# A change to a kernel

A Trainium2 kernel in raw Bass. Each change is traced through the code before it is run; then its result is given, and at the end why.

## The inputs

From the reference program:

~~~python
D_MODEL = 1024
BATCH = 1
SEQ = 512
DEPTH = 1
DEC_BATCH = 8
DEC_SEQ = 16
PAST_LEN = 512
CHUNK = 64
Q_BLOCK = 128
GDN_HEADS = 4
GDN_DK = 128
GDN_DV = 128
CONV_W = 4
DIFF_HEADS = 4
DIFF_DK = 64
DIFF_DV = 128
ROT_DIM = DIFF_DK // 4
ROPE_THETA = 500000.0
D_FF = 2816
EPS = 1e-6
GDN_QK = GDN_HEADS * GDN_DK
GDN_V = GDN_HEADS * GDN_DV
CONV_CH = 2 * GDN_QK + GDN_V
DIFF_QK = DIFF_HEADS * 2 * DIFF_DK
DIFF_V = DIFF_HEADS * DIFF_DV
MIX_WIDTH = GDN_V + DIFF_V
IN_SPLITS = [CONV_CH,
             CONV_CH + GDN_HEADS,
             CONV_CH + 2 * GDN_HEADS,
             CONV_CH + 2 * GDN_HEADS + GDN_V,
             CONV_CH + 2 * GDN_HEADS + GDN_V + DIFF_QK,
             CONV_CH + 2 * GDN_HEADS + GDN_V + 2 * DIFF_QK]
IN_COLS = IN_SPLITS[-1] + DIFF_V
kernel_name = 'hymba_gdn_diffattn_macaron_stream_step'
_drawn_inputs = setup_inputs
def setup_inputs(seed: int = 0) -> dict:
    key = jax.random.key(seed)
    ks = jax.random.split(key, 32)
    nrm = lambda i, shape, s: jax.random.normal(ks[i], shape, jnp.float32) * s
    dt = jnp.exp(jax.random.uniform(ks[9], (DEPTH, GDN_HEADS), jnp.float32, math.log(1e-3), math.log(1e-1)))
    return {
        'x_prompt': nrm(0, (BATCH, SEQ, D_MODEL), 1.0),
        'x_sample': nrm(1, (DEC_BATCH, DEC_SEQ, D_MODEL), 1.0),
        'cache_k': nrm(2, (DEPTH, DEC_BATCH, PAST_LEN, DIFF_HEADS, 2, DIFF_DK), 1.0),
        'cache_v': nrm(3, (DEPTH, DEC_BATCH, PAST_LEN, DIFF_HEADS, DIFF_DV), 1.0),
        'state_gdn': nrm(4, (DEPTH, DEC_BATCH, GDN_HEADS, GDN_DK, GDN_DV), 1.0),
        'state_conv': nrm(5, (DEPTH, DEC_BATCH, CONV_W - 1, CONV_CH), 1.0),
        'ffn1_norm': 1.0 + nrm(6, (DEPTH, D_MODEL), 0.02),
        'ffn1_w_gu': nrm(7, (DEPTH, D_MODEL, 2 * D_FF), D_MODEL ** -0.5),
        'ffn1_w_down': nrm(8, (DEPTH, D_FF, D_MODEL), D_FF ** -0.5),
        'mix_norm': 1.0 + nrm(10, (DEPTH, D_MODEL), 0.02),
        'w_in': nrm(11, (DEPTH, D_MODEL, IN_COLS), D_MODEL ** -0.5),
        'conv_w': nrm(12, (DEPTH, CONV_W, CONV_CH), CONV_W ** -0.5),
        'a_log': jnp.log(jax.random.uniform(ks[13], (DEPTH, GDN_HEADS), jnp.float32, 1.0, 16.0)),
        'dt_bias': dt + jnp.log(-jnp.expm1(-dt)),
        'gdn_out_norm': 1.0 + nrm(14, (DEPTH, GDN_DV), 0.02),
        'q_norm': 1.0 + nrm(15, (DEPTH, DIFF_DK), 0.02),
        'k_norm': 1.0 + nrm(16, (DEPTH, DIFF_DK), 0.02),
        'lambda_q': nrm(17, (DEPTH, 2, DIFF_DK), 0.1),
        'lambda_k': nrm(18, (DEPTH, 2, DIFF_DK), 0.1),
        'diff_out_norm': 1.0 + nrm(19, (DEPTH, DIFF_DV), 0.02),
        'w_out': nrm(20, (DEPTH, MIX_WIDTH, D_MODEL), MIX_WIDTH ** -0.5),
        'ffn2_norm': 1.0 + nrm(21, (DEPTH, D_MODEL), 0.02),
        'ffn2_w_gu': nrm(22, (DEPTH, D_MODEL, 2 * D_FF), D_MODEL ** -0.5),
        'ffn2_w_down': nrm(23, (DEPTH, D_FF, D_MODEL), D_FF ** -0.5),
    }
def setup_inputs(seed=0):
    import zlib
    import numpy as np
    out = dict(_drawn_inputs(seed))
    spreads = {}
    factors = {'ffn1_norm': 4.52,
     'gdn_out_norm': 8.0,
     'q_norm': 6.048,
     'lambda_q': 2.824,
     'lambda_k': 3.833,
     'diff_out_norm': 6.214,
     'ffn2_norm': 8.0}
    for name, (base, spread) in spreads.items():
        noise = np.random.default_rng([zlib.crc32(name.encode()), seed]).standard_normal(out[name].shape)
        drawn = base * np.exp(spread * noise) if base else spread * noise
        out[name] = __import__('jax').numpy.asarray(drawn.astype(out[name].dtype))
    for name, factor in factors.items():
        out[name] = (out[name] * factor).astype(out[name].dtype)
    return out
~~~

## The kernel

This version passes the check below. Parts that the changes do not touch are left out, as marked.

~~~python
import math
from contextlib import ExitStack
import numpy as np
import concourse.bass as bass
from concourse import mybir
F32 = mybir.dt.float32
F32R = mybir.dt.float32r
ALU = mybir.AluOpType
ACT = mybir.ActivationFunctionType
AX = mybir.AxisListType
P = 128
D = 1024
KT = D // P
PROMPT = 512
STREAMS, STEP = 8, 16
TOK = PROMPT + STREAMS * STEP
TT = TOK // P
FF = 2816
FT = FF // P
HALF = TOK // 2
EPS = 1e-6
BANK = 512
# ... lines 23 to 25 left out
HEADS = 4
DK = 64
MAPS = 2
CONV_T = 12
BA_COL, Z_COL = 1536, 1544
PAST = 512
LAM_INIT = 0.8 - 0.6 * math.exp(0.0)
NEG = -1e30
LEVELS = [1, 2, 4, 8, 16, 32, 64]
def const_layout():
# ... lines 36 to 38 left out
    at, out = 0, {}
# ... lines 40 to 43 left out
CONST, CONST_COLS = const_layout()
def constants():
    c = np.zeros((P, CONST_COLS), np.float32)
    def put(name, a):
        at, w = CONST[name]
        c[:, at:at + w] = a
# ... lines 50 to 70 left out
class Region:
    def __init__(self, nc, start, end):
        self.nc, self.at, self.end = nc, start, end
    def put(self, name, shape, dtype=F32):
        size = 4 * int(np.prod(shape[1:]))
        size = (size + 31) // 32 * 32
        assert self.at + size <= self.end, (name, self.at + size - self.end)
        t = self.nc.alloc_sbuf_tensor_at(name, shape, dtype, offset=self.at)
        self.at += size
        return t
def raw(t):
    return t.bitcast(F32)
def build(nc, io):
    ctx = ExitStack()
    sem = lambda name: ctx.enter_context(nc.semaphore(name))
    with ctx:
        keep = Region(nc, ARENA, ARENA_END)
        x_tok = keep.put("x_tok", [P, TT, D])
# ... lines 89 to 99 left out
        def const(name):
            at, w = CONST[name]
            return consts[:, at:at + w]
        ident = const("ident")
        F0 = keep.at
        ffn_mem = Region(nc, F0, ARENA_END)
        aT = ffn_mem.put("aT", [P, FT, TOK])
        ring_at = ffn_mem.at
        raw_gu = ffn_mem.put("raw_gu", [P, 2, 2, KT, P])
        gu_hi = ffn_mem.put("gu_hi", [P, 2, 2, KT, P], F32R)
        gu_lo = ffn_mem.put("gu_lo", [P, 2, 2, KT, P], F32R)
        silu_gate = ffn_mem.put("silu_gate", [P, 2, TOK])
        ring_end = ffn_mem.at
        CH = [(0, 2), (2, 6), (6, 14), (14, 22)]
        wd = [[None] * 4, [None] * 4]
        wd[0][0] = ffn_mem.put("wd00", [P, 2, BANK])
        wd[0][1] = ffn_mem.put("wd01", [P, 4, BANK])
        over_h = Region(nc, h_at, h_end)
        wd[0][2] = over_h.put("wd02", [P, 8, BANK])
# ... lines 119 to 130 stand in the diff
        psum = [psum_all[:, i, :] for i in range(8)]
        s_const = sem("const_loaded")
        s_x = sem("x_loaded")
# ... lines 134 to 140 left out
        norm_sems = {n: sem(f"norm_{w}") for n, w in dict(
# ... lines 142 to 146 left out
            hi="hi",
            lo="lo").items()}
# ... lines 149 to 156 left out
        ffn_sems = {n: sem(f"ffn_{w}") for n, w in dict(
            hi="gate_up_hi", lo="gate_up_lo",
            mm="gate_up_product",
            silu="silu",
# ... lines 161 to 165 left out
        FFN_STEPS = dict(hi=2 * FT, lo=2 * FT, mm=2 * FT, silu=2 * FT, a=2 * FT, dhi=4 * FT,
                         dlo=4 * FT, dmm=2 * (FT - 1), out=2 * TT, res=2 * TT)
        gu_loaded = [sem(f"ffn_gate_up_loaded{i}") for i in range(2)]
        down_loaded = [[sem(f"ffn_down_loaded{h}{c}") for c in range(4)] for h in range(2)]
        class Ffn:
            def __init__(self, r, norm):
                self.n = norm
                self.w = [Count(q, 16 * FT * r) for q in gu_loaded]
                self.wd = [[Count(q, 16 * r) for q in qs] for qs in down_loaded]
                (self.hi, self.lo, self.mm, self.silu, self.a, self.dhi, self.dlo, self.dmm,
# ... lines 176 to 182 stand in the diff
                    act.wait_ge(*s.sq(t))
                nc.scalar.activation(sq_junk[:], x_tok[:, t, :], ACT.Square,
# ... lines 185 to 190 stand in the diff
                t, half = n // 2, n % 2
                act.wait_ge(*s.tr(n + 1))
# ... lines 193 to 199 stand in the diff
            dve.wait_ge(*s.var(1))
            nc.vector.reciprocal(stats[:, 1, :], stats[:, 3, :]).then_inc(s.var.sem, 1)
            dve.wait_ge(*s.rstd(1))
            def scale(t):
                if t >= 2:
                    dve.wait_ge(*s.tr(2 * (t - 1)))
                nc.vector.scalar_tensor_tensor(x_norm[:, t % 2, :], x_tok[:, t, :],
                                               stats[:, 2, t:t + 1], gain[:], ALU.mult,
                                               ALU.mult).then_inc(s.xn.sem, 1)
            scale(0)
# ... lines 210 to 215 stand in the diff
                for half in range(2):
                    n = 2 * t + half
                    dve.wait_ge(*s.hi(n + 1))
                    cols = (slice(None), slice(4 * half, 4 * half + 4), slice(t * P, (t + 1) * P))
                    nc.vector.tensor_tensor(
                        hT_lo[cols], psum[n % 4].rearrange("p (k c) -> p k c", k=4),
                        raw(hT_hi[cols]), ALU.subtract).then_inc(s.lo.sem, 1)
        def norm_pe(pe, s, src=lambda t, c: x_norm[:, t % 2, c:c + P], ready=None):
            for n in range(2 * TT):
# ... lines 225 to 229 left out
                if n >= 4:
                    pe.wait_ge(*s.lo(n - 3))
# ... lines 232 to 236 left out
        def bank_pair(which, slot):
            b = 4 * slot + 2 * which
# ... lines 239 to 246 stand in the diff
                                 gu[:, :, bass.ds(which * FF + j * P, P)]).then_inc(s.w[slot].sem, 16)
            load(0, 0)
            load(1, 1)
            dn = w_down.rearrange("(k p) c -> p k c", p=P)
            def load_down(half, c):
# ... lines 252 to 257 stand in the diff
                    sp.wait_ge(*s.lo(2 * (j + slot) - 2))
                    load(j + slot, slot)
            load_down(0, 0)
            load_down(0, 1)
            sp.wait_ge(*s.mm(2 * FT))
            load_down(0, 2)
            load_down(0, 3)
            load_down(1, 0)
# ... lines 266 to 312 stand in the diff
                                act.wait_ge(*s.dmm(FT - 1))
                            else:
# ... lines 315 to 317 left out
                    with act.Fori(a // 2, b // 2) as pair:
                        j = 2 * pair
                        for slot in range(2):
# ... lines 321 to 332 stand in the diff
                for part in range(2):
                    dve.wait_ge(*s.silu(2 * j + part + 1))
# ... lines 335 to 350 stand in the diff
                dve.wait_ge(*s.dhi(n + 1))
                nc.vector.tensor_tensor(a_lo[:, slot, :], aT[:, j, :], raw(a_hi[:, slot, :]),
                                        ALU.subtract).then_inc(s.dlo.sem, 1)
# ... lines 354 to 361 stand in the diff
                            down_split(half, c, j + slot, slot)
                    if half == 1 and c == 0:
# ... lines 364 to 367 left out
        def residual(dve, s, half, t):
            dve.wait_ge(*s.out(half * TT + t + 1))
            cols = x_tok[:, t, half * BANK:(half + 1) * BANK]
            nc.vector.scalar_tensor_tensor(cols, psum[(half * TT + t) % 8], 0.5, cols,
                                           ALU.mult, ALU.add).then_inc(s.res.sem, 1)
# ... lines 373 to 377 left out
        def ffn_pe(pe, s):
            def gate_up(j, slot):
                for which in range(2):
                    for k in range(KT):
                        for part in range(2):
                            tok = slice(part * HALF, (part + 1) * HALF)
# ... lines 384 to 386 left out
                    last.then_inc(s.mm.sem, 1)
            pe.wait_ge(*s.n.lo(2 * TT))
            for slot in range(2):
                pe.wait_ge(*s.lo(2 * slot + 2))
                gate_up(slot, slot)
            with pe.Fori(1, FT // 2) as pair:
                j = 2 * pair
                for slot in range(2):
                    pe.wait_ge(*s.lo(2 * (j + slot) + 2))
                    pe.wait_ge(*s.a(2 * (j + slot) - 2))
                    gate_up(j + slot, slot)
# ... lines 398 to 403 stand in the diff
                    last = three(psum[(half * TT + t) % 8], a_hi[:, slot, tok],
                                 a_lo[:, slot, tok], wd_hi[:, slot, :], wd_lo[:, slot, :],
                                 start, stop)
# ... lines 407 to 413 stand in the diff
                with pe.Fori(1, FT // 2 - 1) as pair:
                    j = 2 * pair
                    for slot in range(2):
                        down(half, j + slot, slot, False, False).then_inc(s.dmm.sem, 1)
                down(half, FT - 2, 0, False, False).then_inc(s.dmm.sem, 1)
# ... lines 419 to 430 left out
        gates = small.put("gates", [P, 20, TT, HEADS])
# ... lines 432 to 438 left out
        k_at = mixm.at
        k_tok = mixm.put("k_tok", [P, TT, BANK])
        v_at = mixm.at
        v_tok = mixm.put("v_tok", [P, TT, BANK])
        tok_at = mixm.at
        tok = mixm.put("tok", [P, TT, CONV_T, P])
        c_at = mixm.at
        cT = mixm.put("cT", [P, CONV_T, TOK])
        c_end = d_at = mixm.at
# ... lines 448 to 450 left out
        d_end = mixm.at
# ... lines 452 to 480 left out
        a1 = Region(nc, h_at, h_end)
# ... lines 482 to 484 left out
        KTc = a1.put("KTc", [P, HEADS, PAST])
        pc = a1.put("pc", [P, BANK])
        a2 = Region(nc, d_at, d_end)
# ... lines 488 to 494 stand in the diff
        Cm = nc.alloc_sbuf_tensor_at("Cm", [P, P], F32, offset=p_at + 3072)
# ... lines 496 to 507 stand in the diff
            conv_hi conv_lo conv_product conv_padded conv_sum conv_silu tail_transposed tail_rows
            tail_stored baT_copied ba_tr ba_copied
# ... lines 510 to 517 left out
            kt_mm kt_copied ssc_mm s_nmax s_probs s_comb sp_mm sp_copied spv_mm
            od_chain od_act od_done wo_hi wo_lo wo_step wo_res
            """.split()}
# ... lines 521 to 527 stand in the diff
        w_in = io["w_in"][0].rearrange("(k p) c -> p k c", p=P)
        w_out = io["w_out"][0].rearrange("(k p) c -> p k c", p=P)
        V = nc.vector
        def link(eng, s, n, ins):
            ins.then_inc(N[s], 1)
            eng.wait_ge(N[s], n)
        def bc(ap, n):
            return ap.unsqueeze(2).broadcast_to([ap.shape[0], ap.shape[1], n])
# ... lines 536 to 586 left out
        def conv_act(act):
            def split(j, slot):
                act.wait_ge(s_cvw[slot], 8 * (j - slot) + 16)
                nc.scalar.activation(cv_hi[:, slot], raw_cv[:, slot], ACT.Copy)\
                    .then_inc(N["conv_hi"], 1)
# ... lines 592 to 600 left out
            def silu(j):
                act.wait_ge(N["conv_sum"], 11 * j + 11)
                nc.scalar.activation(cT[:, j, :], cT[:, j, :], ACT.Silu).then_inc(N["conv_silu"], 1)
# ... lines 604 to 629 left out
        def streams(x):
            return x[:, 515:667].rearrange("p (b s) -> p b s", s=19)
        def conv_dve(dve):
# ... lines 633 to 637 left out
            def split(j, slot):
                dve.wait_ge(N["conv_hi"], j + 1)
                V.tensor_tensor(cv_lo[:, slot], raw_cv[:, slot], raw(cv_hi[:, slot]), ALU.subtract)\
                    .then_inc(N["conv_lo"], 1)
# ... lines 642 to 716 left out
        def group_act(act):
            def split(n):
                act.wait_ge(s_gw[n // 4 % 2], 16 * (n // 8 + 1))
                if n >= 2:
                    act.wait_ge(N["group_step"], n - 1)
                nc.scalar.activation(b_hi[:, n % 2], raw_b[:, n // 4 % 2, n % 4], ACT.Copy)\
                    .then_inc(N["group_hi"], 1)
# ... lines 724 to 754 left out
        def evac(act, i, t):
# ... lines 756 to 760 left out
            dst = (q_tok, k_tok, v_tok, z)[i][:, t, :]
            nc.scalar.activation(dst, psum[t], ACT.Silu if i == 3 else ACT.Copy)\
                .then_inc(N["group_evac"], 1)
        def group_dve(dve):
            def split(n):
                dve.wait_ge(N["group_hi"], n + 1)
                V.tensor_tensor(b_lo[:, n % 2], raw_b[:, n // 4 % 2, n % 4],
                                raw(b_hi[:, n % 2]), ALU.subtract).then_inc(N["group_lo"], 1)
# ... lines 769 to 861 left out
        gt = lambda i: gates[:, i]
# ... lines 863 to 986 left out
        hc = lambda h: slice(h * P, (h + 1) * P)
        def gdn_dve(dve, t):
# ... lines 989 to 1032 left out
        def gdn_state_dve(dve, t):
# ... lines 1034 to 1043 left out
        def gdn_act(act, t):
# ... lines 1045 to 1237 left out
        def streams_act(act):
# ... lines 1239 to 1245 left out
        def streams_dve(dve):
# ... lines 1247 to 1263 left out
            for h in range(HEADS):
                S = S_s[h % 2]
# ... lines 1266 to 1277 left out
                for half in range(2):
                    part = S[:, 4 * half:4 * half + 4, :]
                    V.tensor_tensor(part, part, b4(7 - 2 * half), ALU.add)\
# ... lines 1281 to 1287 stand in the diff
                ssum, o_sq[:].rearrange("p t (h d) -> p (t h) d", d=P), AX.X, ALU.add))
# ... lines 1289 to 1294 stand in the diff
                o = tok[:, t, 0:4, :]
                link(dve, "og_chain", n + 1, V.tensor_tensor(o, o, bc(gates[:, G_D, t, :], P),
                                                             ALU.mult))
                link(dve, "og_chain", n + 2, V.tensor_tensor(o, o, over(gdn_gain[:], HEADS),
# ... lines 1299 to 1304 stand in the diff
            act.wait_ge(N["oc4"], 4)
# ... lines 1306 to 1313 stand in the diff
            for n in range(2 * TT):
# ... lines 1315 to 1329 left out
        def qkT_act(act):
            act.wait_ge(N["qbd_zero"], 1)
            for n in range(2 * TT):
# ... lines 1333 to 1342 left out
                else:
                    dst = (qT, kTn)[w][:, :, t * P:(t + 1) * P]
# ... lines 1345 to 1347 left out
        UNITS = [(qt, h) for qt in range(4) for h in range(HEADS)]
# ... lines 1349 to 1414 left out
        def att_act(act):
            for u in range(len(UNITS) + 1):
# ... lines 1417 to 1435 left out
                if u:
                    act.wait_ge(N["pv_mm"], u)
                    nc.scalar.activation(q_tok[:, qt, hc(h)], psum[3][:, 0:P], ACT.Copy)\
                        .then_inc(N["pv_copied"], 1)
                yield
        def cache_sync(sp):
            ck = io["cache_k"][0].rearrange("b (k p) h m d -> b p k (h m d)", p=P)
            cv = io["cache_v"][0].rearrange("b (k p) h d -> b p k (h d)", p=P)
            sp.wait_ge(N["group_step"], 4 * KT)
            sp.wait_ge(N["qkT_mm"], 2 * TT)
            sp.wait_ge(N["kv_stored"], 64)
            for b in range(STREAMS):
# ... lines 1448 to 1457 stand in the diff
                for h in heads:
# ... lines 1459 to 1464 left out
                    last.then_inc(N["kt_mm"], 1)
# ... lines 1466 to 1477 left out
            def turn(b):
                pe.wait_ge(N["s_comb"], b + 1)
                for k in range(4):
                    nc.tensor.matmul(psum[0][:, hc(k)], ps[:, hc(k)], Cm[:], start=True, stop=True)
                nc.tensor.matmul(psum[1][0:STEP, 0:P], ps[:, PAST:PAST + STEP], Cm[:], start=True,
# ... lines 1483 to 1498 stand in the diff
                    last.then_inc(N["spv_mm"], 1)
            pe.wait_ge(N["pv_copied"], 16)
# ... lines 1501 to 1566 left out
        def cache_dve(dve):
# ... lines 1568 to 1595 left out
            for b in range(STREAMS):
# ... lines 1597 to 1604 left out
                if b + 1 < STREAMS:
                    maximum(b + 1)
                yield
# ... lines 1608 to 1649 stand in the diff
                half, k = n // KT, n % KT
# ... lines 1651 to 1663 stand in the diff
                    for t in range(TT):
# ... lines 1665 to 1667 left out
        def wout_residual(dve, half, t):
            dve.wait_ge(N["wo_step"], (half + 1) * KT)
            cols = x_tok[:, t, half * BANK:(half + 1) * BANK]
            V.tensor_tensor(cols, psum[(half * TT + t) % 8], cols, ALU.add).then_inc(N["wo_res"], 1)
        def wout_pe(pe):
            pe.wait_ge(*on.lo(2 * TT))
            for n in range(2 * KT):
                half, k = n // KT, n % KT
                pe.wait_ge(N["wo_lo"], n + 1)
                for t in range(TT):
                    c = slice(t * P, (t + 1) * P)
                    if k == 0 and half == 1 and (TT + t) % 8 < TT:
                        pe.wait_ge(N["wo_res"], (TT + t) % 8 + 1)
# ... lines 1681 to 1683 left out
        s_wo = [sem(f"w_out_loaded{i}") for i in range(2)]
        psum_flat = psum_all[:].rearrange("p b c -> p (b c)")
        gls = small.put("stream_decay", [P, HEADS, STREAMS])
        def attention_steps(eng, groups, heads, prompt, cache):
            yield from groups(eng)
# ... lines 1689 to 1695 stand in the diff
                yield from tile(eng, t)
# ... lines 1697 to 1702 stand in the diff
            while attending:
# ... lines 1704 to 1710 stand in the diff
        def _(sp):
            sp.dma_start(x_tok[:, 0:4, :], io["x_prompt"][0].rearrange("(t p) c -> p t c", p=P))\
                .then_inc(s_x, 16)
            sp.dma_start(x_tok[:, 4, :], io["x_sample"].rearrange("b s c -> (b s) c"))\
                .then_inc(s_x, 16)
# ... lines 1716 to 1722 stand in the diff
            cache_sync(sp)
            wout_sync(sp)
            ffn_sync(sp, f2, io["ffn2_w_gu"][0], io["ffn2_w_down"][0], N["wo_res"])
            sp.wait_ge(*f2.res(2 * TT))
# ... lines 1727 to 1732 left out
        def _(pool):
            pool.wait_ge(N["tail_rows"], 3)
            pool.dma_start(io["conv_prompt"][0, 0], conv_out[0:3, :]).then_inc(N["tail_stored"], 16)
            pool.dma_start(io["conv_sample"][0].rearrange("b w c -> (b w) c"), conv_out[3:27, :])\
                .then_inc(N["tail_stored"], 16)
            pool.wait_ge(N["x_spilled"], 32)
            for t in range(TT):
                gdn_pool(pool, t)
                if t == 3:
                    pool.wait_ge(N["S_ready"], 17)
# ... lines 1743 to 1783 stand in the diff
            pe.wait_ge(s_const, 16)
            norm_pe(pe, f1.n)
            ffn_pe(pe, f1)
# ... lines 1787 to 1790 left out
            norm_pe(pe, on, lambda t, c: (z if c < BANK else q_tok)[:, t, c % BANK:c % BANK + P],
                    lambda e, t, half: e.wait_ge(N["od_done" if half else "og_done"], t + 1))
# ... lines 1793 to 1805 left out
def kernel(**inputs):
# ... lines 1807 to 1811 left out
    for name, a in [(n, inputs[n]) for n in INPUTS] + [("consts", consts), ("rotary", rotary)]:
        a = np.ascontiguousarray(a)
        arrays[name] = a
        io[name] = nc.dram_tensor(name, a.shape, mybir.dt.from_np(a.dtype), kind="ExternalInput").ap()
    for name, shape in OUTPUTS.items():
        io[name] = nc.dram_tensor(name, shape, F32, kind="ExternalOutput").ap()
# ... lines 1818 to 1820 left out
~~~

## The check

Each version is built for the chip and then run in the instruction-level simulator with its race detector on. The run must end, and the outputs must be finite and agree with the reference within bounds. A version can fail by a data race, a semaphore race, a deadlock, NaN or inf, wrong values, a read of memory that it has not written, or a refusal by the build. The simulator fills memory that was never written with NaN and refuses most reads of bytes that still belong to an earlier tile. The race detector takes semaphore waits and drains, with what follows from them, as order. Queue order serves between TensorE's matmuls and transposes, except in the row-tile case below; on another engine it does not order a compute instruction's write after an earlier compute instruction's read, whatever the distance. It also counts as data races, when nothing orders them, two engines on one PSUM bank and 32-partition quadrant, reads included; two matmuls from different row tiles of one tiling mode into one bank and quadrant; and two Pool instructions in which different Q7 cores both read or both write the same 16 partitions, the cores being counted from each operand's start partition. A wait on an engine's compute instruction covers its earlier compute instructions. Most reads of SBUF or PSUM bytes last written under another tensor's name are refused, padding included.

## Change 1, to the kernel above

~~~diff
--- before.py
+++ after.py
@@ -119,12 +119,12 @@
         wd[0][3] = over_h.put("wd03", [P, 8, BANK])
         wd[1][1] = over_h.put("wd11", [P, 4, BANK])
         over_ring = Region(nc, ring_at, ring_end)
-        wd[1][2] = over_ring.put("wd12", [P, 8, BANK])
-        wd[1][3] = over_ring.put("wd13", [P, 8, BANK])
         a_hi = over_ring.put("a_hi", [P, 2, TOK], F32R)
         a_lo = over_ring.put("a_lo", [P, 2, TOK], F32R)
         wd_hi = over_ring.put("wd_hi", [P, 2, BANK], F32R)
         wd_lo = over_ring.put("wd_lo", [P, 2, BANK], F32R)
+        wd[1][2] = over_ring.put("wd12", [P, 8, BANK])
+        wd[1][3] = over_ring.put("wd13", [P, 8, BANK])
         wd[1][0] = nc.alloc_sbuf_tensor_at("wd10", [P, 2, BANK], F32, offset=over_ring.at) \
             if over_ring.at + 4096 <= ring_end else x_norm[:, 0, :].rearrange("p (a b) -> p a b", a=2)
         psum_all = ctx.enter_context(nc.psum_tensor("psum_all", [P, 8, BANK], F32))
@@ -176,7 +176,7 @@
                  self.out, self.res) = (Count(ffn_sems[n], FFN_STEPS[n] * r) for n in
                                         "hi lo mm silu a dhi dlo dmm out res".split())
         f1, f2 = Ffn(0, Norm(0)), Ffn(1, Norm(3))
-        def norm_act(act, s, x_ready):
+        def norm_act(act, s, x_ready, ahead=lambda act: None):
             for t in range(TT):
                 x_ready(act, t)
                 if t:
@@ -185,6 +185,7 @@
                                      accum_out=stats[:, 0, t:t + 1]).then_inc(s.sq.sem, 1)
             act.wait_ge(*s.var(2))
             nc.scalar.activation(stats[:, 2, :], stats[:, 1, :], ACT.Sqrt).then_inc(s.rstd.sem, 1)
+            ahead(act)
             split_act(act, s)
         def split_act(act, s):
             for n in range(2 * TT):
@@ -193,7 +194,7 @@
                 nc.scalar.activation(
                     hT_hi[:, 4 * half:4 * half + 4, t * P:(t + 1) * P],
                     psum[n % 4].rearrange("p (k c) -> p k c", k=4), ACT.Copy).then_inc(s.hi.sem, 1)
-        def norm_dve(dve, s):
+        def norm_dve(dve, s, ahead=lambda dve: None):
             dve.wait_ge(*s.sq(TT))
             nc.vector.tensor_scalar(stats[:, 3, :], stats[:, 0, :], 1.0 / D, EPS, ALU.mult,
                                     ALU.add).then_inc(s.var.sem, 1)
@@ -210,6 +211,8 @@
             for t in range(TT):
                 if t + 1 < TT:
                     scale(t + 1)
+                if t == 2:
+                    ahead(dve)
                 split_dve(dve, s, t)
         def split_dve(dve, s, t):
             if True:
@@ -239,8 +242,6 @@
             return psum[b], psum[b + 1]
         def ffn_sync(sp, s, w_gu, w_down, before=None):
             gu = w_gu.rearrange("(k p) c -> p k c", p=P)
-            if before is not None:
-                sp.wait_ge(before, 2 * TT)
             def load(j, slot):
                 for which in range(2):
                     sp.dma_start(raw_gu[:, slot, which],
@@ -252,6 +253,8 @@
                 a, b = CH[c]
                 sp.dma_start(wd[half][c][:, :, :], dn[:, a:b, half * BANK:(half + 1) * BANK])\
                     .then_inc(s.wd[half][c].sem, 16)
+            if before is not None:
+                sp.wait_ge(before, 2 * TT)
             with sp.Fori(1, FT // 2) as pair:
                 j = 2 * pair
                 for slot in range(2):
@@ -266,47 +269,55 @@
             load_down(1, 1)
             load_down(1, 2)
             load_down(1, 3)
+        def gu_split_act(act, s, j, slot):
+            act.wait_ge(*s.w[slot](16 * (j - slot) + 32))
+            for which in range(2):
+                nc.scalar.activation(gu_hi[:, slot, which], raw_gu[:, slot, which],
+                                     ACT.Copy).then_inc(s.hi.sem, 1)
+        def gu_split_dve(dve, s, j, slot):
+            for which in range(2):
+                dve.wait_ge(*s.hi(2 * j + which + 1))
+                nc.vector.tensor_tensor(gu_lo[:, slot, which], raw_gu[:, slot, which],
+                                        raw(gu_hi[:, slot, which]), ALU.subtract)\
+                    .then_inc(s.lo.sem, 1)
         def ffn_act(act, s):
-            def split(j, slot):
-                if slot == 0:
-                    pass
-                act.wait_ge(*s.w[slot](16 * (j - slot) + 32))
-                for which in range(2):
-                    nc.scalar.activation(gu_hi[:, slot, which], raw_gu[:, slot, which],
-                                         ACT.Copy).then_inc(s.hi.sem, 1)
             def silu(j, slot):
-                for n in range(1):
-                    g = bank_pair(0, slot)
+                g = bank_pair(0, slot)
                 act.wait_ge(*s.mm(2 * j + 1))
                 for part in range(2):
                     nc.scalar.activation(silu_gate[:, slot, part * HALF:(part + 1) * HALF],
                                          g[part][:, 0:HALF], ACT.Silu).then_inc(s.silu.sem, 1)
-            split(0, 0)
-            split(1, 1)
-            silu(0, 0)
-            with act.Fori(1, FT // 2) as pair:
-                j = 2 * pair
-                act.wait_ge(*s.mm(2 * j - 2))
-                split(j, 0)
-                act.wait_ge(*s.a(2 * j - 2))
-                silu(j - 1, 1)
-                act.wait_ge(*s.mm(2 * j))
-                split(j + 1, 1)
-                act.wait_ge(*s.a(2 * j - 2))
-                silu(j, 0)
-            act.wait_ge(*s.a(2 * (FT - 2)))
-            silu(FT - 1, 1)
             def down_split(half, c, j, slot):
                 a, _ = CH[c]
                 nc.scalar.activation(a_hi[:, slot, :], aT[:, j, :], ACT.Copy).then_inc(s.dhi.sem, 1)
                 nc.scalar.activation(wd_hi[:, slot, :], wd[half][c][:, j - a, :], ACT.Copy)\
                     .then_inc(s.dhi.sem, 1)
+            gu_split_act(act, s, 1, 1)
+            silu(0, 0)
+            with act.Fori(1, FT // 2) as pair:
+                j = 2 * pair
+                act.wait_ge(*s.mm(2 * j - 2))
+                gu_split_act(act, s, j, 0)
+                act.wait_ge(*s.a(2 * j - 2))
+                silu(j - 1, 1)
+                act.wait_ge(*s.mm(2 * j))
+                gu_split_act(act, s, j + 1, 1)
+                act.wait_ge(*s.a(2 * j - 2))
+                silu(j, 0)
+            act.wait_ge(*s.lo(2 * FT))
+            act.wait_ge(*s.mm(2 * FT - 2))
+            act.wait_ge(*s.wd[0][0](16))
+            down_split(0, 0, 0, 0)
+            act.wait_ge(*s.a(2 * (FT - 2)))
+            silu(FT - 1, 1)
             for half in range(2):
                 for c, (a, b) in enumerate(CH):
                     act.wait_ge(*s.wd[half][c](16))
                     if c == 0:
                         for slot in range(2):
                             if half == 0:
+                                if slot == 0:
+                                    continue
                                 act.wait_ge(*s.mm(2 * FT))
                                 act.wait_ge(*s.a(2 * FT))
                             elif slot == 0:
@@ -321,12 +332,6 @@
                             act.wait_ge(*s.dmm(half * (FT - 1) + j + slot - 1))
                             down_split(half, c, j + slot, slot)
         def ffn_dve(dve, s):
-            def split(j, slot):
-                for which in range(2):
-                    dve.wait_ge(*s.hi(2 * j + which + 1))
-                    nc.vector.tensor_tensor(gu_lo[:, slot, which], raw_gu[:, slot, which],
-                                            raw(gu_hi[:, slot, which]), ALU.subtract)\
-                        .then_inc(s.lo.sem, 1)
             def hidden(j, slot):
                 dve.wait_ge(*s.mm(2 * j + 2))
                 u = bank_pair(1, slot)
@@ -335,16 +340,14 @@
                     nc.vector.tensor_tensor(aT[:, j, part * HALF:(part + 1) * HALF],
                                             silu_gate[:, slot, part * HALF:(part + 1) * HALF],
                                             u[part][:, 0:HALF], ALU.mult).then_inc(s.a.sem, 1)
-            split(0, 0)
-            split(1, 1)
+            gu_split_dve(dve, s, 1, 1)
             hidden(0, 0)
             with dve.Fori(1, FT // 2) as pair:
                 j = 2 * pair
-                split(j, 0)
+                gu_split_dve(dve, s, j, 0)
                 hidden(j - 1, 1)
-                split(j + 1, 1)
+                gu_split_dve(dve, s, j + 1, 1)
                 hidden(j, 0)
-            hidden(FT - 1, 1)
             def down_split(half, c, j, slot):
                 a, _ = CH[c]
                 n = 2 * (half * FT + j)
@@ -354,8 +357,13 @@
                 dve.wait_ge(*s.dhi(n + 2))
                 nc.vector.tensor_tensor(wd_lo[:, slot, :], wd[half][c][:, j - a, :],
                                         raw(wd_hi[:, slot, :]), ALU.subtract).then_inc(s.dlo.sem, 1)
+            down_split(0, 0, 0, 0)
+            hidden(FT - 1, 1)
+            down_split(0, 0, 1, 1)
             for half in range(2):
                 for c, (a, b) in enumerate(CH):
+                    if half == 0 and c == 0:
+                        continue
                     with dve.Fori(a // 2, b // 2) as pair:
                         j = 2 * pair
                         for slot in range(2):
@@ -398,6 +406,8 @@
             def down(half, j, slot, start, stop):
                 pe.wait_ge(*s.dlo(2 * (half * FT + j) + 2))
                 for t in range(TT):
+                    if start and half == 0 and t == 4:
+                        pe.wait_ge(*s.silu(2 * FT))
                     if start and half == 1 and (TT + t) % 8 < TT:
                         pe.wait_ge(*s.res((TT + t) % 8 + 1))
                     tok = slice(t * P, (t + 1) * P)
@@ -407,7 +417,7 @@
                     if stop:
                         last.then_inc(s.out.sem, 1)
                 return last
-            pe.wait_ge(*s.a(2 * FT))
+            pe.wait_ge(*s.a(2 * FT - 2))
             for half in range(2):
                 for slot in range(2):
                     down(half, slot, slot, slot == 0, False).then_inc(s.dmm.sem, 1)
@@ -488,7 +498,8 @@
         K_c = [a2.put("K_c0", [P, 4, BANK]),
                nc.alloc_sbuf_tensor_at("K_c1", [P, 4, BANK], F32, offset=k_at)]
         V_c = a2.put("V_c", [P, 4, BANK])
-        V_n = a2.put("V_n", [STEP, BANK])
+        V_c = [V_c, nc.alloc_sbuf_tensor_at("V_c1", [P, 4, BANK], F32, offset=v_at)]
+        V_n = [a2.put("V_n0", [STEP, BANK]), a1.put("V_n1", [STEP, BANK])]
         p_at = a2.at
         pr = a2.put("pr", [P, 2, BANK])
         ps = nc.alloc_sbuf_tensor_at("ps", [P, PAST + STEP], F32, offset=p_at)
@@ -496,12 +507,11 @@
         pT = a1.put("pT", [P, BANK])
         pTn = a2.put("pTn", [STEP, P])
         od_sq = nc.alloc_sbuf_tensor_at("od_sq", [P, TT, BANK], F32, offset=h_at)
-        wout = Region(nc, tok_at, c_at)
-        raw_o = wout.put("raw_o", [P, KT, BANK])
+        raw_o = [nc.alloc_sbuf_tensor_at(f"raw_o{i}", [P, KT, BANK], F32, offset=at)
+                 for i, at in enumerate((tok_at, k_at))]
+        wout = Region(nc, d_end - 8192, d_end)
         o_hi = wout.put("o_hi", [P, 2, BANK], F32R)
         o_lo = wout.put("o_lo", [P, 2, BANK], F32R)
-        wout2 = Region(nc, c_at, c_end)
-        raw_o1 = wout2.put("raw_o1", [P, KT, BANK])
         mn, on = Norm(1), Norm(2)
         N = {n: sem(n) for n in """
             x_spilled x_back params_loaded conv_rows_loaded hist_transposed hist_ready pad_zero
@@ -521,7 +531,7 @@
         s_cvw = [sem(f"conv_loaded{i}") for i in range(2)]
         s_gw = [sem(f"group_loaded{i}") for i in range(2)]
         s_K = [sem(f"k_cache_loaded{i}") for i in range(2)]
-        s_V = sem("v_cache_loaded")
+        s_V = [sem(f"v_cache_loaded{i}") for i in range(2)]
         s_ss_in = [sem(f"stream_state_loaded{i}") for i in range(2)]
         s_ss_out = [sem(f"stream_state_stored{i}") for i in range(2)]
         x_mid = nc.dram_tensor("x_mid", [TOK, D], F32, kind="Internal").ap()
@@ -1281,7 +1291,7 @@
                         .then_inc(N["ss_ready"], 1)
                 yield
         def gdn_out_dve(dve):
-            o4 = tok[:, :, 0:4, :]
+            yield
             dve.wait_ge(N["og_act"], TT)
             ssum = gates[:, G_A].rearrange("p t h -> p (t h)")
             link(dve, "og_chain", 1, V.tensor_reduce(
@@ -1289,6 +1299,7 @@
             link(dve, "og_chain", 2, V.tensor_scalar(gt(G_B), gt(G_A), 1.0 / P, EPS, ALU.mult,
                                                      ALU.add))
             V.reciprocal(gt(G_C), gt(G_B)).then_inc(N["og_chain"], 1)
+            yield
             dve.wait_ge(N["og_act"], TT + 1)
             for t in range(TT):
                 n = 3 + 2 * t
@@ -1299,6 +1310,7 @@
                                                              ALU.mult))
                 zt = z[:, t, :].rearrange("p (h d) -> p h d", d=P)
                 V.tensor_tensor(zt, zt, o, ALU.mult).then_inc(N["og_done"], 1)
+                yield
         def gdn_out_act(act):
             act.wait_ge(N["o_copied"], 4)
             act.wait_ge(N["ss_ready"], 12)
@@ -1306,8 +1318,12 @@
             for t in range(TT):
                 nc.scalar.activation(o_sq[:, t, :].rearrange("p (h d) -> p h d", d=P),
                                      tok[:, t, 0:4, :], ACT.Square).then_inc(N["og_act"], 1)
+            yield
+            yield
             act.wait_ge(N["og_chain"], 3)
             nc.scalar.activation(gt(G_D), gt(G_C), ACT.Sqrt).then_inc(N["og_act"], 1)
+            for t in range(TT):
+                yield
         def qkT_pe(pe):
             pe.wait_ge(N["group_evac"], 4 * TT)
             pe.wait_ge(N["qk_done"], 4)
@@ -1448,10 +1464,13 @@
                 if b >= 2:
                     sp.wait_ge(N["kt_mm"], 4 * (b - 1))
                 sp.dma_start(K_c[b % 2][:], ck[b]).then_inc(s_K[b % 2], 16)
-                if b:
-                    sp.wait_ge(N["spv_mm"], b)
-                sp.dma_start(V_c[:], cv[b]).then_inc(s_V, 16)
-                sp.dma_start(V_n[:], v_tok[STEP * b:STEP * b + STEP, 4, :]).then_inc(s_V, 16)
+                if b >= 2:
+                    sp.wait_ge(N["spv_mm"], b - 1)
+                elif b == 1:
+                    sp.wait_ge(N["pv_mm"], len(UNITS))
+                sp.dma_start(V_c[b % 2][:], cv[b]).then_inc(s_V[b % 2], 16)
+                sp.dma_start(V_n[b % 2][:], v_tok[STEP * b:STEP * b + STEP, 4, :])\
+                    .then_inc(s_V[b % 2], 16)
         def cache_pe(pe):
             def keys(b, heads):
                 pe.wait_ge(s_K[b % 2], 16 * (b // 2 + 1))
@@ -1483,16 +1502,16 @@
                                  stop=True).then_inc(N["sp_mm"], 1)
             def values(b, heads):
                 pe.wait_ge(N["sp_copied"], 2 * b + 2)
-                pe.wait_ge(s_V, 32 * (b + 1))
+                pe.wait_ge(s_V[b % 2], 32 * (b // 2 + 1))
                 rows = slice(32 * (b // 2), 32 * (b // 2) + 32)
                 for h in heads:
                     out = psum[4][rows, hc(h)]
                     for k in range(4):
                         nc.tensor.matmul(out, pT[:, P * k + 32 * h:P * k + 32 * h + 32],
-                                         V_c[:, k, hc(h)], start=b % 2 == 0 and h == 0 and k == 0,
+                                         V_c[b % 2][:, k, hc(h)], start=b % 2 == 0 and h == 0 and k == 0,
                                          stop=False, skip_group_check=True,
                                          tile_position=(0, 32 * (b // 2)))
-                    last = nc.tensor.matmul(out, pTn[:, 32 * h:32 * h + 32], V_n[:, hc(h)],
+                    last = nc.tensor.matmul(out, pTn[:, 32 * h:32 * h + 32], V_n[b % 2][:, hc(h)],
                                             start=False, stop=True, skip_group_check=True,
                                             tile_position=(0, 32 * (b // 2)))
                 if h == HEADS - 1:
@@ -1608,42 +1627,59 @@
                 if b + 1 < STREAMS:
                     combine(b + 1)
                 yield
-        def diff_out_act(act):
-            act.wait_ge(N["pv_copied"], 17)
-            act.wait_ge(N["spv_mm"], STREAMS)
-            for t in range(TT):
+        OUT_TILES = [range(0, 4), range(4, 5)]
+        def diff_out_act(act, part):
+            tiles = OUT_TILES[part]
+            a, b = tiles[0], tiles[-1] + 1
+            act.wait_ge(N["pv_copied"], (16, 17)[part])
+            if part:
+                act.wait_ge(N["spv_mm"], STREAMS)
+            for t in tiles:
                 nc.scalar.activation(od_sq[:, t, :], q_tok[:, t, :], ACT.Square)\
                     .then_inc(N["od_act"], 1)
-            act.wait_ge(N["od_chain"], 3)
-            nc.scalar.activation(gt(G_SSQ), gt(G_SSK), ACT.Sqrt).then_inc(N["od_act"], 1)
-        def diff_out_dve(dve):
-            dve.wait_ge(N["od_act"], TT)
-            link(dve, "od_chain", 1, V.tensor_reduce(
-                gates[:, G_RQ].rearrange("p t h -> p (t h)"),
-                od_sq[:].rearrange("p t (h d) -> p (t h) d", d=P), AX.X, ALU.add))
-            link(dve, "od_chain", 2, V.tensor_scalar(gt(G_RK), gt(G_RQ), 1.0 / P, EPS, ALU.mult,
-                                                     ALU.add))
-            V.reciprocal(gt(G_SSK), gt(G_RK)).then_inc(N["od_chain"], 1)
-            dve.wait_ge(N["od_act"], TT + 1)
-            link(dve, "od_chain", 4, V.tensor_scalar(gt(G_E), gt(G_SSQ), 1.0 - LAM_INIT, None,
-                                                     ALU.mult))
-            for t in range(TT):
+            yield
+            act.wait_ge(N["od_chain"], (3, 3 + 4 + 4)[part])
+            nc.scalar.activation(gates[:, G_SSQ, a:b], gates[:, G_SSK, a:b], ACT.Sqrt)\
+                .then_inc(N["od_act"], 1)
+            for t in tiles:
+                yield
+        def diff_out_dve(dve, part):
+            tiles = OUT_TILES[part]
+            a, b = tiles[0], tiles[-1] + 1
+            n = (0, 8)[part]
+            g = lambda i: gates[:, i, a:b]
+            dve.wait_ge(N["od_act"], (4, 6)[part])
+            link(dve, "od_chain", n + 1, V.tensor_reduce(
+                g(G_RQ).rearrange("p t h -> p (t h)"),
+                od_sq[:, a:b].rearrange("p t (h d) -> p (t h) d", d=P), AX.X, ALU.add))
+            link(dve, "od_chain", n + 2, V.tensor_scalar(g(G_RK), g(G_RQ), 1.0 / P, EPS, ALU.mult,
+                                                         ALU.add))
+            V.reciprocal(g(G_SSK), g(G_RK)).then_inc(N["od_chain"], 1)
+            yield
+            dve.wait_ge(N["od_act"], (5, 7)[part])
+            link(dve, "od_chain", n + 4, V.tensor_scalar(g(G_E), g(G_SSQ), 1.0 - LAM_INIT, None,
+                                                         ALU.mult))
+            for t in tiles:
                 o = q_tok[:, t, :].rearrange("p (h d) -> p h d", d=P)
-                link(dve, "od_chain", 5 + t, V.tensor_tensor(o, o, bc(gates[:, G_E, t, :], P),
-                                                             ALU.mult))
+                link(dve, "od_chain", n + 5 + t - a, V.tensor_tensor(
+                    o, o, bc(gates[:, G_E, t, :], P), ALU.mult))
                 V.tensor_tensor(o, o, over(diff_gain[:], HEADS), ALU.mult).then_inc(N["od_done"], 1)
+                yield
+        def wout_pool(pool):
+            pool.wait_ge(N["og_done"], TT)
+            pool.wait_ge(N["S_stored"], 16)
+            for stored in s_ss_out:
+                pool.wait_ge(stored, 32)
+            pool.dma_start(raw_o[0][:], w_out[:, :, 0:BANK]).then_inc(s_wo[0], 16)
+            pool.dma_start(x_tok[:, 0:4, :], x_mid[0:PROMPT, :].rearrange("(t p) c -> p t c", p=P))\
+                .then_inc(N["x_back"], 16)
+            pool.dma_start(x_tok[:, 4, :], x_mid[PROMPT:TOK, :]).then_inc(N["x_back"], 16)
         def wout_sync(sp):
+            sp.wait_ge(N["kt_mm"], 4 * STREAMS)
+            sp.wait_ge(N["spv_mm"], STREAMS)
+            sp.dma_start(raw_o[1][:], w_out[:, :, BANK:D]).then_inc(s_wo[1], 16)
+            sp.wait_ge(N["od_done"], TT)
             sp.wait_ge(N["og_done"], TT)
-            sp.wait_ge(N["S_stored"], 16)
-            for stored in s_ss_out:
-                sp.wait_ge(stored, 32)
-            for half, dst in enumerate((raw_o, raw_o1)):
-                sp.dma_start(dst[:], w_out[:, :, half * BANK:(half + 1) * BANK])\
-                    .then_inc(s_wo[half], 16)
-            sp.dma_start(x_tok[:, 0:4, :], x_mid[0:PROMPT, :].rearrange("(t p) c -> p t c", p=P))\
-                .then_inc(N["x_back"], 16)
-            sp.dma_start(x_tok[:, 4, :], x_mid[PROMPT:TOK, :]).then_inc(N["x_back"], 16)
-            sp.wait_ge(N["od_done"], TT)
             sp.dma_start(gain[:], io["ffn2_norm"].to_broadcast([P, D])).then_inc(s_gain[2], 16)
         def wout_act(act):
             for n in range(2 * KT):
@@ -1651,13 +1687,13 @@
                 act.wait_ge(s_wo[half], 16)
                 if n >= 2:
                     act.wait_ge(N["wo_step"], n - 1)
-                nc.scalar.activation(o_hi[:, n % 2], (raw_o, raw_o1)[half][:, k, :], ACT.Copy)\
+                nc.scalar.activation(o_hi[:, n % 2], raw_o[half][:, k, :], ACT.Copy)\
                     .then_inc(N["wo_hi"], 1)
         def wout_dve(dve):
             for n in range(2 * KT):
                 half, k = n // KT, n % KT
                 dve.wait_ge(N["wo_hi"], n + 1)
-                V.tensor_tensor(o_lo[:, n % 2], (raw_o, raw_o1)[half][:, k, :], raw(o_hi[:, n % 2]),
+                V.tensor_tensor(o_lo[:, n % 2], raw_o[half][:, k, :], raw(o_hi[:, n % 2]),
                                 ALU.subtract).then_inc(N["wo_lo"], 1)
                 if n == KT + 1:
                     dve.wait_ge(N["x_back"], 32)
@@ -1689,7 +1725,7 @@
             yield from heads(eng)
             yield from prompt(eng)
             yield from cache(eng)
-        def delta_steps(eng, tokens, gates, tile, state, streams):
+        def delta_steps(eng, tokens, gates, tile, state, streams, out=None, diff_out=None):
             yield from tokens(eng)
             yield from gates(eng)
             for t in range(TT):
@@ -1697,6 +1733,9 @@
                 if t < 4 and state is not None:
                     yield from state(eng, t)
             yield from streams(eng)
+            if out is not None:
+                yield from out(eng)
+                yield from diff_out(eng, 0)
         def by_turns(attention, delta):
             turn = 0
             attending = True
@@ -1704,7 +1743,9 @@
                 attending = next(attention, "end") is None
                 next(delta, None)
                 turn += 1
-            for _ in delta:
+            finish(delta)
+        def finish(steps):
+            for _ in steps:
                 pass
         block = ctx.enter_context(nc.Block())
         @block.sync
@@ -1716,7 +1757,6 @@
             sp.dma_start(consts[:], io["consts"]).then_inc(s_const, 16)
             sp.dma_start(gain[:], io["ffn1_norm"].to_broadcast([P, D])).then_inc(s_gain[0], 16)
             ffn_sync(sp, f1, io["ffn1_w_gu"][0], io["ffn1_w_down"][0])
-            sp.wait_ge(*f1.dlo(4 + 0))
             sp.wait_ge(*f1.mm(2 * FT))
             sp.dma_start(gain[:], io["mix_norm"].to_broadcast([P, D])).then_inc(s_gain[1], 16)
             conv_sync(sp)
@@ -1743,41 +1783,42 @@
                     pool.dma_start(io["gdn_prompt"][0, 0].rearrange("h k v -> k h v"), S_p[:])\
                         .then_inc(N["S_stored"], 16)
             streams_pool(pool)
-            pool.wait_ge(N["S_stored"], 16)
-            for stored in s_ss_out:
-                pool.wait_ge(stored, 32)
+            wout_pool(pool)
+            pool.wait_ge(N["tail_stored"], 32)
         @block.scalar
         def _(act):
-            norm_act(act, f1.n, lambda e, t: e.wait_ge(s_x, 32) if t == 0 else None)
+            norm_act(act, f1.n, lambda e, t: e.wait_ge(s_x, 32) if t == 0 else None,
+                     lambda e: gu_split_act(e, f1, 0, 0))
             ffn_act(act, f1)
             norm_act(act, mn, lambda e, t: e.wait_ge(*f1.res(6 + t)))
             conv_act(act)
             by_turns(attention_steps(act, group_act, qkT_act, att_act, cache_act),
-                     delta_steps(act, tok_act, gate_act, gdn_act, None, streams_act))
-            gdn_out_act(act)
-            diff_out_act(act)
+                     delta_steps(act, tok_act, gate_act, gdn_act, None, streams_act,
+                                 gdn_out_act, diff_out_act))
+            finish(diff_out_act(act, 1))
             split_act(act, on)
             wout_act(act)
-            norm_act(act, f2.n, lambda e, t: e.wait_ge(N["wo_res"], 6 + t))
+            norm_act(act, f2.n, lambda e, t: e.wait_ge(N["wo_res"], 6 + t),
+                     lambda e: gu_split_act(e, f2, 0, 0))
             ffn_act(act, f2)
         @block.vector
         def _(dve):
             dve.wait_ge(s_gain[0], 16)
-            norm_dve(dve, f1.n)
+            norm_dve(dve, f1.n, lambda e: gu_split_dve(e, f1, 0, 0))
             ffn_dve(dve, f1)
             dve.wait_ge(s_gain[1], 16)
             norm_dve(dve, mn)
             dve.wait_ge(*mn.lo(2 * TT))
             conv_dve(dve)
             by_turns(attention_steps(dve, group_dve, qkT_dve, att_dve, cache_dve),
-                     delta_steps(dve, tok_dve, gate_dve, gdn_dve, gdn_state_dve, streams_dve))
-            gdn_out_dve(dve)
-            diff_out_dve(dve)
+                     delta_steps(dve, tok_dve, gate_dve, gdn_dve, gdn_state_dve, streams_dve,
+                                 gdn_out_dve, diff_out_dve))
+            finish(diff_out_dve(dve, 1))
             for t in range(TT):
                 split_dve(dve, on, t)
             wout_dve(dve)
             dve.wait_ge(s_gain[2], 16)
-            norm_dve(dve, f2.n)
+            norm_dve(dve, f2.n, lambda e: gu_split_dve(e, f2, 0, 0))
             ffn_dve(dve, f2)
         @block.tensor
         def _(pe):
~~~

### Trace

1. The diff, in order.
 - `over_ring`: `a_hi`, `a_lo`, `wd_hi`, `wd_lo` now come first, then `wd12`, `wd13`.
 - `norm_act`/`norm_dve`: an `ahead` hook, used to split gate/up slot 0 early (`raw_gu`, `gu_hi`, `gu_lo`, semaphores `hi`, `lo`).
 - `ffn_sync`: the `before` wait moves behind `load(0, 0)` and `load(1, 1)`.
 - `ffn_act`, `ffn_dve`: split helpers hoisted; `down_split(0, 0, 0, 0)` moves ahead of `silu(FT - 1, 1)` and `hidden(FT - 1, 1)`.
 - `ffn_pe`: starts down at `a(2 * FT - 2)`, with a `silu(2 * FT)` wait at t == 4.
 - `V_c`, `V_n`, `s_V` doubled; `raw_o`, `o_hi`, `o_lo` re-placed.
 - `gdn_out_*` and `diff_out_*` become generators, the latter in two parts; `od_chain`/`od_act` renumbered.
 - `wout_pool` takes the first `w_out` half and the `x_mid` reload; `wout_sync` keeps the second half and the gain.
 - Block bodies rewired; the `dlo` wait before `mm` on SP is dropped; Pool waits on `tail_stored`.

2. Ring bytes, relative to `ring_at`. `raw_gu` is 2·2·8·128·4 = 16384: [0, 16384). `gu_hi` [16384, 32768). `gu_lo` [32768, 49152). `silu_gate` is 2·640·4 = 5120: [49152, 54272), with slot 0 at [49152, 51712) and slot 1 at [51712, 54272).
 Old overlay: `wd12` [0, 16384), `wd13` [16384, 32768), then `a_hi` to 37888, `a_lo` to 43008, `wd_hi` to 47104, `wd_lo` to 51200.
 New overlay: `a_hi` [0, 5120), `a_lo` [5120, 10240), `wd_hi` [10240, 14336), `wd_lo` [14336, 18432), `wd12` [18432, 34816), `wd13` [34816, 51200).
 The end is 51200 in both, and 51200 + 4096 = 55296 exceeds 54272, so `wd10` stays on `x_norm`.

3. Does the early `down_split(0, 0, 0, 0)` write over live ring bytes? ACT waits `lo(2 * FT)` = 44, so every read of `raw_gu` by both splitters has finished. `a_hi` slot 0 is [0, 2560) and `wd_hi` slot 0 is [10240, 12288), both inside `raw_gu`. On DVE, `a_lo` slot 0 [5120, 7680) and `wd_lo` slot 0 [14336, 16384) are also `raw_gu`. `wd_lo` slot 1 [16384, 18432) lies in `gu_hi` slot 0, but DVE writes it in `down_split(0, 0, 1, 1)`, after `hidden(FT - 1, 1)` has waited `mm(44)`. This closes.

4. Is the DMA into `wd13` safe in its new place? SP order is `load_down(0, 0)`, `load_down(0, 1)`, `sp.wait_ge(*s.mm(2 * FT))`, then (0,2), (0,3), (1,0), (1,1), (1,2), (1,3). The line numbers 260 to 268 are contiguous, so no other wait stands among them. The guard on `wd13` is `mm(44)` and whatever follows from it.
 - `gu_hi` and `gu_lo` bytes are read by PE up to `gate_up(21, 1)`, whose last increment is `mm` = 44. Those are covered.
 - `wd13` also covers [49152, 51200), which is `silu_gate` slot 0. Its last writer is ACT's `silu(20, 0)`, and its last reader is DVE's `hidden(20, 0)`, which increments `a` to 41 and 42.

5. Does `mm(44)` imply that `hidden(20, 0)` finished? In the last trip of the PE loop, pair = 10, j = 20. Slot 1 waits `lo(2 * 21 + 2)` = 44 and `a(2 * 21 - 2)` = 40, then runs `gate_up(21, 1)`. `a` = 40 is the end of `hidden(19, 1)`. `lo` = 44 is the end of `gu_split_dve(21, 1)`. The DVE loop body is split(20, 0), `hidden(19, 1)`, split(21, 1), `hidden(20, 0)`, so the 44th `lo` is raised before `hidden(20, 0)` issues. Neither wait reaches `a` = 41 or 42. PE waits on `a(2 * FT - 2)` = 42 only afterwards, at the start of down. The three omitted lines in `gate_up` sit in its innermost loop at the matmul call and show no wait.

6. Does ACT at least order its write of slot 0? `silu(20, 0)` waits `mm(41)` and `a(38)`. It follows split(21, 1), whose `hi` counts feed `lo` 44, so it too comes after the last ACT event that PE needs. It is unordered with the `wd13` DMA.

7. Does some other line reach SP? Earlier SP waits are `lo(2 * (j + slot) - 2)`, at most `lo(40)`. There is no `a`, `silu` or `dhi` wait before `load_down(1, 3)`. DMAs ahead of it on the queue are not waited for by SP either, and the Trainium skill's DMA page says that completion semaphores are the ordering a kernel has. In the old layout the bytes [49152, 51200) belonged to `wd_lo`, written by DVE after its own `hidden(21, 1)`, and `wd13` lay on `gu_hi`, which `mm(44)` does cover. The reordering removed that cover: the DMA write of [49152, 51200) is unordered with the DVE read in `hidden(20, 0)` and the ACT write in `silu(20, 0)`. In time, `gate_up(21, 1)` is long and the values are probably right, but the detector judges by semaphore order. This holds in f1, early in the run.

8. PSUM in the early down. Half 0 uses banks 0 to 4. Slot 0 banks 0 to 3 are free at `a(42)`. Bank 4 is the gate bank read by `silu(21, 1)`, guarded by `silu(2 * FT)` at t == 4. Banks 6 and 7, read by `hidden(21, 1)`, wait for half 1, whose `dlo` comes later on DVE. Clean.

9. The `ahead` hook: ACT waits the two load increments through `w[0](32)`, then makes `hi` 1 and 2. DVE at t == 2 waits those before `lo` 1 and 2. ACT's `ahead` precedes `split_act`, so there is no cycle.

10. Cache: `V_c[b % 2]` receives 32 per use, and `32 * (b // 2 + 1)` matches. Refill at b ≥ 2 waits `spv_mm` b − 1, the finish of turn b − 2. `V_c1` at `v_at` waits `pv_mm` 16. `V_n` reads `v_tok` tile 4 at `v_at` + 8192, beyond the 8192 bytes of `V_c1`, so no overlap.

11. `od_chain`: part 0 counts 1, 2, 3, 4 and then 5 to 8; part 1 starts at 9, and the `reciprocal` makes 11 = 3 + 4 + 4. `od_act` is 4, 5, then 6, 7. Consistent.

12. The f2 loads issued before `wo_res` and the new `raw_o`/`o_hi` places depend on left-out offsets; no verdict is drawn.

13. Weighing: the fault in steps 4 to 7 occurs on every build, in the first FFN, from printed lines alone, and precedes anything in the attention part. The forecast is a data race between the `wd13` load and the uses of `silu_gate` slot 0.

Verdict before the run: it fails with a data race (chance of passing: 8 in 100).

### Result

The version failed with a data race.

~~~text
RaceCondition: Single-core race (core 0)
WRITE(wd13_72) without proper synchronization with prior op READ(silu_gate_61) which is DVE instruction #102, but this WRITE is only synchronized with DVE instructions through #101. The current op is SDMA packets on HWDGE queue of SP (qSPDynamicHW) engines 0,1,2,3,4,5,6,7,8,9,10,11,12,13,14,15 (#55 on engine 0).
Prior Instruction I-2243 : DVE TensorTensor out=[dt.float32@aT_57_set:R[DVE_tmp_2248][[14080, 128], [1, 320]]] in=[dt.float32@silu_gate_61_set:[[1280, 128], [1, 320]], dt.float32@psum_all_set+1024:[[4096, 128], [1, 320]]] op=AluOpType.mult  update:S[ffn_hidden]++1
Current Instruction I-214 :  SP DMACopy out=[dt.float32@wd13_72_set:[[4096, 128], [512, 8], [1, 512]]] in=[dt.float32@ffn1_w_down_set+1835520:[[1024, 128], [131072, 8], [1, 512]]] queue=qSPDynamicHW mode=Copy oob_is_err=True cce_op=AluOpType.bypass single_packet=False ant_dge_precooked=True  update:S[ffn_down_loaded13]+=16
~~~

## Trying a fix

Steps 4 to 7 found this fault. The message's WRITE of `wd13_72` is `load_down(1, 3)`, and its prior READ of `silu_gate_61` is DVE #102, reached only through #101. `in=` strides 1280 with offset 0, so slot 0. A repair can bring `a(2 * FT - 2)` to SP before that load.

~~~diff
--- before.py
+++ after.py
@@ -269,4 +269,5 @@
             load_down(1, 1)
             load_down(1, 2)
+            sp.wait_ge(*s.a(2 * FT - 2))
             load_down(1, 3)
         def gu_split_act(act, s, j, slot):
~~~

Count 42 of `a` ends `hidden(20, 0)`, whose reads follow `silu(20, 0)`, so both uses of slot 0 precede the load; `wd13` ends at 51200, before slot 1 at 51712. No cycle arises, since `hidden(20, 0)` needs no later load. The same line serves `f2`. What remains open is a hidden fault: the early `f2` loads, or `od_sq` at `h_at` while cache steps still use `a1`. That lowers the chance considerably. Chance of passing: 62 in 100.

The patched version failed with a data race.

~~~text
RaceCondition: Single-core race (core 0)
WRITE(raw_gu_58) without proper synchronization with prior op WRITE(raw_o0_149) that updates w_out_loaded0 to 16, but this WRITE only waited on w_out_loaded0 >= 0. Both are SDMA packets (numbered per (queue, engine) ring, over the whole run, in the order their producers registered them): prior is packets on SWDGE queue 0 (qPoolDynamic) engines 0,1,2,3,4,5,6,7,8,9,10,11,12,13,14,15 (#11 on engine 0); current is packets on HWDGE queue of SP (qSPDynamicHW) engines 0,1,2,3,4,5,6,7,8,9,10,11,12,13,14,15 (#121 on engine 0): different DMA queues, and nothing but a waited semaphore orders packets acro [cut]
[cut]
~~~

### A second try, on top of the first

The run shows the `wd13` race gone; a second one that it hid now shows, in `f2`. The message, cut at its end, names `WRITE(raw_gu_58)` on SP's queue against Pool's `WRITE(raw_o0_149)`, with `w_out_loaded0` waited only to 0. The tensors share bytes. The change moved `sp.wait_ge(before, 2 * TT)` behind `load(0, 0)` and `load(1, 1)`; before that, `wo_res` 10 covered them. `wout_sync` waits `od_done` and `og_done`, never `s_wo[0]`. Landing alone is not enough: ACT and DVE still read `raw_o`. `wo_lo` 16 covers both, since each `wo_lo` follows its `wo_hi`. It also covers `raw_o[1]`, whose overlap depends on left-out offsets. `raw_gu` ends at `F0` + 72704. Overlap puts `tok_at` above `F0` + 39936, so `o_hi` starts beyond 101376, outside it.

~~~diff
--- before.py
+++ after.py
@@ -1764,4 +1764,5 @@
             cache_sync(sp)
             wout_sync(sp)
+            sp.wait_ge(N["wo_lo"], 2 * KT)
             ffn_sync(sp, f2, io["ffn2_w_gu"][0], io["ffn2_w_down"][0], N["wo_res"])
             sp.wait_ge(*f2.res(2 * TT))
~~~

DVE raises `wo_lo` 16 after the last read of `raw_o`, and its chain holds `wo_step` 14, hence PE's reads of `z` and `q_tok`. The loads still precede the `wo_res` wait, so the early start survives in part. No cycle: the 16 counts need `s_wo` and `x_back`, both issued earlier. Later `f2` loads follow `wo_res` 10. The attention part has already passed the detector; left-out tensors under `raw_gu` are the remaining risk. Chance of passing: 86 in 100.

The patched version passed the check.

The run confirms the two waits together; the `s.a(2 * FT - 2)` line was also run alone, and removed the first message. The patched version was not run on a chip. It cures both faults by real order. It gives up part of the early start: the first `f2` loads no longer overlap the `w_out` splits. `raw_o[0]` alone needs only `wo_lo` 8; whether `raw_o[1]` needs 16 rests on left-out offsets.

## Why change 1 failed

The check's rule decides both faults: a DMA into shared bytes must follow, through waits, the last use by another engine or DMA queue under every earlier name. Before the change `wd13` lay on `gu_hi`, which `mm(44)` covers.

The second fault has the same rule with a refill. New bytes may be loaded only after the old ones have landed and their readers have finished. In `wout_sync`, `od_done` and `og_done` tell SP about the outputs of the two mixers, not about `w_out` weights. Before the change, the wait on `before` stood ahead of the first two loads, and `wo_res` 10 comes after all splits and products.

On a chip nothing orders the pair, and the Trainium skill's overview page calls unsynced concurrent access a real hazard. DVE may start at `mm` 42, a whole `gate_up` earlier than the DMA, so actual damage is unclear; not run.

The trace in hindsight. Steps 4 and 5 decided the first fault, and their recount holds. The message's boundary between #101 and #102 confirms the order in step 5.

Step 6's write by `silu(20, 0)` was equally unordered; the message does not name it, and the patched version's `a` 42 covers it too. Step 1 listed the moved `before` wait, but step 12 drew no verdict on it; the second run showed a race there. Step 7's "values are probably right" stays a guess, not run.

To carry over. When overlaid buffers are reordered, or a wait moves behind a load, recompute each one's byte range and list every old tenant of it. Then check that the guard before its first write follows the last use of each tenant, read or write: a matmul count covers only PE's own work up to that matmul and what PE's waits up to it had reached.
